# A change to a kernel

A Trainium2 kernel in Tile. Each change is traced through the code before it is run; then its result is given, and at the end why.

## The inputs

From the reference program:

~~~python
D_MODEL = 2048
BATCH = 1
SEQ = 256
DEPTH = 1
CHUNK = 64
D_MIX = D_MODEL
D_CONV = D_MIX // 2
D_SSM = D_MIX - D_CONV
CONV_WIDTH = 31
SSM_GROUP = 16
SSM_GROUPS = D_SSM // SSM_GROUP
SSM_STATE = 64
N_MEM = 256
MEM_HEADS = 4
MEM_HEAD_DIM = D_MODEL // MEM_HEADS
PEER_HEADS = 8
PEER_KEYS = 128
PEER_EXPERTS = PEER_KEYS * PEER_KEYS
PEER_DKEY = 128
PEER_HALF = PEER_DKEY // 2
PEER_TOPK = 16
PEER_BLOCK = 128
EPS = 1e-6
kernel_name = "hybrid_conv_s5_peer_memxattn"
F32 = jnp.float32
~~~

The reference program's inputs, by name, type and shape:

~~~text
x: float32 [1, 256, 2048]
mem: float32 [1, 256, 2048]
norm_mix_g: float32 [1, 2048]
w_in: float32 [1, 2048, 3072]
conv_w: float32 [1, 31, 1024]
conv_b: float32 [1, 1024]
conv_ln_g: float32 [1, 1024]
conv_ln_b: float32 [1, 1024]
ssm_lam_re: float32 [1, 64, 64]
ssm_lam_im: float32 [1, 64, 64]
ssm_log_dt: float32 [1, 64]
ssm_b_re: float32 [1, 64, 64, 16]
ssm_b_im: float32 [1, 64, 64, 16]
ssm_c_re: float32 [1, 64, 16, 64]
ssm_c_im: float32 [1, 64, 16, 64]
ssm_d: float32 [1, 1024]
ssm_glu_w: float32 [1, 1024, 1024]
grp_norm_conv_g: float32 [1, 1024]
grp_norm_ssm_g: float32 [1, 1024]
w_out: float32 [1, 2048, 2048]
norm_mem_g: float32 [1, 2048]
mem_norm_g: float32 [1, 2048]
w_q_mem: float32 [1, 2048, 2048]
w_kv_mem: float32 [1, 2048, 4096]
w_o_mem: float32 [1, 2048, 2048]
norm_ffn_g: float32 [1, 2048]
peer_w_q: float32 [1, 2048, 1024]
peer_keys: float32 [1, 8, 2, 128, 64]
peer_u: float32 [1, 16384, 2048]
peer_v: float32 [1, 16384, 2048]
final_norm_g: float32 [2048]
~~~

## The kernel

This version passes the check below. Parts that the changes do not touch are left out, as marked.

~~~python
import math
from contextlib import ExitStack
import concourse.bass as bass
import concourse.tile as tile
from concourse import mybir
from concourse.masks import make_identity
from concourse._compat import with_exitstack
F32 = mybir.dt.float32
F32R = mybir.dt.float32r
BF16 = mybir.dt.bfloat16
I32 = mybir.dt.int32
U32 = mybir.dt.uint32
AF = mybir.ActivationFunctionType
ALU = mybir.AluOpType
AX = mybir.AxisListType
PSUM = bass.MemoryType.PSUM
DRAM = bass.MemoryType.DRAM
P = 128
T = 256
NTT = T // P
D = 2048
KT = D // P
CH = 1024
CQ = CH // P
CW = 31
PAD = CW - 1
KG = 2
AHEAD = 500
S5_AHEAD = 700
NPAIR = 32
NS = 64
NH = 4
HD = D // NH
PH = 8
TOPK = 16
NSLOT = PH * TOPK
NB = 128
EPS = 1e-6
MAGIC = 12582912.0
TWO_PI_HI = 6.28125
TWO_PI_LO = 2.0 * math.pi - 6.28125
NEG = -3.0e38
GATHER_BUFS = 5
KD = 6
DU = KD * P
DG = D - DU
GROUPS = ((1, 1, 2, 2, 2), (2, 2, 2, 2))
GC = 576
GU = 64
DC = D - GC
COLS = [slice(c, min(c + 512, DC)) for c in range(0, DC, 512)]
NCH = len(COLS)
VG_BUFS = 6
VR_BUFS = 4
LRB = 4
NWHOLE = 1
POOL_M = 0
W_IN, W_K, W_V = True, True, True
TAIL_AT = 110
ROUTE_RATE = 2.9
DENSE_RATE = 1.0
BUILD_RATE = 2.9
R_X = "APAV"
R_BY = ("PAAA", "PAVPAPVA")
@with_exitstack
def trunk(ctx, tc, a, out, dbg=None):
    nc = tc.nc
    V, S, G, PE, SY = nc.vector, nc.scalar, nc.gpsimd, nc.tensor, nc.sync
    def bc(ap, shape):
        return ap.to_broadcast(shape)
    consts = ctx.enter_context(tc.tile_pool(name="consts", bufs=1))
    small = ctx.enter_context(tc.tile_pool(name="small", bufs=4))
    dram = ctx.enter_context(tc.tile_pool(name="dram", bufs=1, space=DRAM))
    ident = consts.tile([P, P], F32, name="ident")
    make_identity(nc, ident)
    ones = consts.tile([P, P], F32, name="ones")
    V.memset(ones, 1.0 / CH)
    eps_t = consts.tile([P, 1], F32, name="eps_t")
    V.memset(eps_t, EPS)
    iota = consts.tile([P, T], F32, name="iota")
    G.iota(iota.bitcast(I32), pattern=[[1, T]], base=0, channel_multiplier=0)
    V.tensor_copy(iota, iota.bitcast(I32))
    identb = consts.tile([P, P], BF16, name="identb")
    V.tensor_copy(identb, ident)
    negp = consts.tile([P, 1], F32, name="negp")
    G.iota(negp.bitcast(I32), pattern=[[0, 1]], base=0, channel_multiplier=-1)
    V.tensor_copy(negp, negp.bitcast(I32))
    h_dram = dram.tile([T, D], F32, name="h_dram")
    def split(hi, lo, src):
        S.copy(hi, src)
        V.tensor_sub(lo, src, hi.bitcast(F32))
    def row_bcast(vec):
        return bass.AP(tensor=vec.tensor, offset=vec.offset, ap=[[0, P], [1, D]])
    def rstd_of(dst, ssq, n):
        S.activation(dst, ssq, AF.Sqrt, bias=eps_t[: dst.shape[0]], scale=1.0 / n)
        V.reciprocal(dst, dst)
    def row_rstd(ssq, name):
        r = consts.tile([P, NTT], F32, name=name)
        V.tensor_reduce(r, ssq, axis=AX.X, op=ALU.add)
        rstd_of(r, r, D)
        return r
    wbx = ctx.enter_context(ExitStack())
    uctx = ctx.enter_context(ExitStack())
    with ExitStack() as wctx:
        atx = wctx.enter_context(ExitStack())
        wp = wctx.enter_context(tc.tile_pool(name="wp", bufs=3, side="right"))
        at = atx.enter_context(tc.tile_pool(name="at", bufs=1))
        psm = wctx.enter_context(tc.tile_pool(name="psm", bufs=3, space=PSUM))
        pst = wctx.enter_context(tc.tile_pool(name="pst", bufs=2, space=PSUM))
        def act_tiles(pool=None):
            pool = pool or at
            hi = [pool.tile([P, 4, T], F32R, name=f"aT_hi{j}") for j in range(KT // 4)]
            lo = [pool.tile([P, 4, T], F32R, name=f"aT_lo{j}") for j in range(KT // 4)]
            return hi, lo
        def whole_matmuls(ps, x, raw, j, begin, end, rows_out):
            for i in range(KG):
                k = (j - (KT // KG - NWHOLE)) * KG + i
                first, last = begin and i == 0, end and i == KG - 1
                if rows_out:
                    for tt in range(NTT):
                        PE.matmul(ps[tt], x[:, k, tt * P:(tt + 1) * P], raw[:, i, :], start=first, stop=last)
                else:
                    for cb in range(4):
                        PE.matmul(ps[cb // 2][:, cb % 2, :], raw[:, i, cb * P:(cb + 1) * P], x[:, k, :],
                                  start=first and cb % 2 == 0, stop=last and cb % 2 == 1, skip_group_check=True)
        def linear(x, w, c0, ncol, evac, rows_out, kt=KT, korder=None, pool_lo=False, ahead=AHEAD, whole=None):
            xh, xl = x
            js = korder or range(kt // KG)
            for n, c in enumerate(range(c0, c0 + ncol, 512)):
                ps = [psm.tile([P, 512] if rows_out else [P, 2, T], F32, name="mm", tag="mm") for _ in range(2)]
                for m, j in enumerate(js):
                    with tc.high_priority(offset=ahead):
                        raw = wp.tile([P, KG, 512], F32, name="w_raw", bufs=5)
                        SY.dma_start(raw, w[j * KG * P:(j + 1) * KG * P, c:c + 512].rearrange("(k p) c -> p k c", p=P))
                        full = whole is not None and j >= kt // KG - NWHOLE
                        if full:
                            whole_matmuls(ps, whole, raw, j, m == 0, m == len(js) - 1, rows_out)
                            continue
                        hi = wp.tile([P, KG, 512], F32R, name="w_hi")
                        lo = wp.tile([P, KG, 512], F32R, name="w_lo")
                        S.copy(hi, raw)
                        if pool_lo and m % 2 == POOL_M:
                            G.tensor_sub(raw, raw, hi.bitcast(F32))
                            S.copy(lo, raw)
                        else:
                            V.tensor_sub(lo, raw, hi.bitcast(F32))
                    for i in range(KG):
                        k = j * KG + i
                        first, last = m == 0 and i == 0, m == len(js) - 1 and i == KG - 1
                        ah, al = xh[k // 4][:, k % 4, :], xl[k // 4][:, k % 4, :]
                        if rows_out:
                            for tt in range(NTT):
                                o = ps[tt]
                                ts = slice(tt * P, (tt + 1) * P)
                                PE.matmul(o, ah[:, ts], hi[:, i, :], start=first, stop=False)
                                PE.matmul(o, ah[:, ts], lo[:, i, :], start=False, stop=False)
                                PE.matmul(o, al[:, ts], hi[:, i, :], start=False, stop=last)
                        else:
                            for cb in range(4):
                                o = ps[cb // 2][:, cb % 2, :]
                                wh = hi[:, i, cb * P:(cb + 1) * P]
                                wl = lo[:, i, cb * P:(cb + 1) * P]
                                PE.matmul(o, wh, ah, start=first and cb % 2 == 0, stop=False, skip_group_check=True)
                                PE.matmul(o, wh, al, start=False, stop=False, skip_group_check=True)
                                PE.matmul(o, wl, ah, start=False, stop=last and cb % 2 == 1, skip_group_check=True)
                for half in range(2):
                    evac(n, half, ps[half])
                yield n
        def run(g):
            for _ in g:
                pass
        h1_dram = dram.tile([P, NTT, D], F32, name="h1_dram")
        k_dram = dram.tile([P, KT, T], F32, name="k_dram")
        v_dram = dram.tile([P, NTT, D], F32, name="v_dram")
        with ExitStack() as mctx:
            rows = mctx.enter_context(tc.tile_pool(name="rows", bufs=1))
            mp = mctx.enter_context(tc.tile_pool(name="mp", bufs=1))
            s5w = mctx.enter_context(tc.tile_pool(name="s5w", bufs=2))
            psb = mctx.enter_context(tc.tile_pool(name="psb", bufs=1, space=PSUM))
            def load_norm(src, gain, name):
                ssq = consts.tile([P, NTT, 4], F32, name=f"ssq_{name}")
                x = act_tiles()
                xw = mp.tile([P, NWHOLE * KG, T], F32, name="x_whole")
                for n in range(4):
                    cs_ = slice(512 * n, 512 * n + 512)
                    xc = rows.tile([P, NTT, 512], F32, name="xc", bufs=2)
                    SY.dma_start(xc, src[:, cs_].rearrange("(t p) d -> p t d", p=P))
                    gb = rows.tile([P, 512], F32, name="gb", bufs=2)
                    SY.dma_start(gb, row_bcast(gain)[:, cs_])
                    for tt in range(NTT):
                        junk = rows.tile([P, 512], F32, name="sqj")
                        S.activation(junk, xc[:, tt, :], AF.Square, accum_out=ssq[:, tt, n:n + 1])
                    V.tensor_mul(xc, xc, bc(gb[:, None, :], [P, NTT, 512]))
                    for tt in range(NTT):
                        pt = pst.tile([P, 4, P], F32, name="pt", tag="pt")
                        for i in range(4):
                            PE.transpose(pt[:, i, :], xc[:, tt, i * P:(i + 1) * P], ident)
                        ts = slice(tt * P, (tt + 1) * P)
                        split(x[0][n][:, :, ts], x[1][n][:, :, ts], pt)
                        k0 = max(KT - NWHOLE * KG - 4 * n, 0)
# ... lines 201 to 203 left out
                r8 = small.tile([P, NTT], F32, name="r8")
                V.tensor_scalar(r8, r, float(CH), None, op0=ALU.mult)
                dg = mp.tile([P, NTT, P], F32, name="dg", bufs=1)
                pr = pst.tile([P, T], F32, name="pr", tag="pt")
                for tt in range(NTT):
                    V.tensor_scalar(dg[:, tt, :], ident, r8[:, tt:tt + 1], None, op0=ALU.mult)
                    PE.matmul(pr[:, tt * P:(tt + 1) * P], ones, dg[:, tt, :], start=tt == 0, stop=tt == 1,
                              skip_group_check=True)
                rb = mp.tile([P, T], F32, name="rstd_bc")
                V.tensor_copy(rb, pr)
                return x, xw, r, rb
            def scaled(dst, ps, rb):
                S.copy(dst, ps)
                G.tensor_mul(dst, dst, bc(rb[:, None, :], [P, 2, T]))
            xT, xW, _, rbx = load_norm(a["x"], a["norm_mix_g"], "x")
            uT = mp.tile([P, CQ, T], F32, name="uT")
            run(linear(xT, a["w_in"], 2 * CH, CH, lambda n, half, ps: V.tensor_mul(
                uT[:, 4 * n + 2 * half:4 * n + 2 * half + 2, :], ps, bc(rbx[:, None, :], [P, 2, T])), False, ahead=0))
            lamr = rows.tile([NPAIR, P], F32, name="lamr", tag="gb", bufs=2)
            SY.dma_start(lamr, a["ssm_lam_re"].rearrange("(j w) p -> j (w p)", w=2))
            lami = rows.tile([NPAIR, P], F32, name="lami", tag="gb", bufs=2)
            SY.dma_start(lami, a["ssm_lam_im"].rearrange("(j w) p -> j (w p)", w=2))
            ldt = mp.tile([NPAIR, 2], F32, name="ldt")
            SY.dma_start(ldt, a["ssm_log_dt"].rearrange("(j w) -> j w", w=2))
            dtt = mp.tile([NPAIR, 2], F32, name="dtt")
            S.activation(dtt, ldt, AF.Exp)
            pack = mp.tile([NPAIR, 4, P], F32, name="pack")
            dtb = bc(dtt[:, :, None], [NPAIR, 2, NS])
            V.tensor_copy(pack[:, 0, :], lamr)
            V.tensor_copy(pack[:, 1, :], lami)
# ... lines 234 to 237 left out
            ptp = pst.tile([P, 4, P], F32, name="pt", tag="pt")
            for i in range(4):
                PE.transpose(ptp[:, i, :NPAIR], pack[:, i, :], ident[:NPAIR, :NPAIR])
            lam = mp.tile([P, 4, NPAIR], F32, name="lam")
            V.tensor_copy(lam, ptp[:, :, :NPAIR])
            lr, li, er, ei = (lam[:, i, :] for i in range(4))
            sc = mp.tile([P, 16, NPAIR], F32, name="sc")
            def s(i):
                return sc[:, i, :]
            rad = mp.tile([P, NPAIR], F32, name="rad")
# ... lines 248 to 254 left out
            fh = mp.tile([P, NPAIR], F32R, name="fh")
            S.copy(fh, s(2))
            fl = mp.tile([P, NPAIR], F32, name="fl")
            V.tensor_sub(fl, s(2), fh.bitcast(F32))
            S.activation(s(3), s(2), AF.Sin, scale=6.283185)
            S.activation(s(4), s(2), AF.Sin, scale=math.pi)
            V.tensor_mul(s(5), s(4), s(4))
            V.tensor_scalar(s(5), s(5), -2.0, 1.0, op0=ALU.mult, op1=ALU.add)
# ... lines 263 to 278 left out
            BT = [mp.tile([P, 2, CQ, P], F32R, name=f"BT{i}") for i in range(2)]
            CT = mp.tile([P, 2, CQ, P], F32, name="CT")
            for half in range(2):
                js = slice(half * 16, half * 16 + 16)
                braw = rows.tile([P, 2, 16, 16], F32, name="braw", tag="xc", bufs=2)
                for i, nm in enumerate(("ssm_b_re", "ssm_b_im")):
                    SY.dma_start(braw[:, i], a[nm].rearrange("(j w) p h -> (w p) j h", w=2)[:, js, :])
                bbd = rows.tile([P, 2, 16, 2, 16], F32, name="bbd", tag="xc", bufs=2)
                V.memset(bbd, 0.0)
                tb = rows.tile([P, 2, 16, 16], F32, name="tb", tag="sqj")
                for i, (u, v, op) in enumerate(((cr, ci, ALU.subtract), (ci, cr, ALU.add))):
                    V.tensor_mul(tb[:, 0], braw[:, 0], bc(u[:, js, None], [P, 16, 16]))
                    V.tensor_mul(tb[:, 1], braw[:, 1], bc(v[:, js, None], [P, 16, 16]))
                    for w in range(2):
                        ws = slice(w * NS, (w + 1) * NS)
                        V.tensor_tensor(bbd[ws, i, :, w, :], tb[ws, 0], tb[ws, 1], op=op)
                for i in range(2):
                    pt = pst.tile([P, 4, P], F32, name="pt", tag="pt")
# ... lines 297 to 300 left out
            par_i = mp.tile([P, 1], I32, name="par_i")
            G.iota(par_i, pattern=[[0, 1]], base=0, channel_multiplier=1)
            V.tensor_scalar(par_i, par_i, 4, 1, op0=ALU.logical_shift_right, op1=ALU.bitwise_and)
            par = mp.tile([P, 2], F32, name="par")
            V.tensor_copy(par[:, 1:2], par_i)
            V.tensor_scalar(par[:, 0:1], par[:, 1:2], -1.0, 1.0, op0=ALU.mult, op1=ALU.add)
            for i, nm in enumerate(("ssm_c_re", "ssm_c_im")):
                craw = rows.tile([P, CQ, NS], F32, name="craw", tag="xc", bufs=2)
                SY.dma_start(craw, a[nm].rearrange("(q g) h p -> (g h) q p", q=CQ))
                cbd = rows.tile([P, CQ, 2, NS], F32, name="cbd", tag="xc", bufs=2)
# ... lines 311 to 313 left out
                for hh in range(2):
                    pt = pst.tile([P, 4, P], F32, name="pt", tag="pt")
                    for q in range(4):
                        PE.transpose(pt[:, q, :], cbd[:, hh * 4 + q].rearrange("p w s -> p (w s)"), ident)
                    S.copy(CT[:, i, hh * 4:hh * 4 + 4, :], pt)
            vecs = mp.tile([6 * CQ, P], F32, name="vecs")
            for i, nm in enumerate(("conv_b", "conv_ln_g", "conv_ln_b", "grp_norm_conv_g", "grp_norm_ssm_g",
                                    "ssm_d")):
                SY.dma_start(vecs[i * CQ:(i + 1) * CQ, :], a[nm].rearrange("(q p) -> q p", p=P))
            cw = rows.tile([CW, CH], F32, name="cw", tag="xc", bufs=2)
            SY.dma_start(cw, a["conv_w"])
            pt = pst.tile([P, 4, P], F32, name="pt", tag="pt")
            PE.transpose(pt[:, 0, :6 * CQ], vecs, ident[:6 * CQ, :6 * CQ])
            colv = mp.tile([P, 6, CQ], F32, name="colv")
            V.tensor_copy(colv.rearrange("p a q -> p (a q)"), pt[:, 0, :6 * CQ])
            cwT = mp.tile([P, CQ, CW], F32, name="cwT")
            for hh in range(2):
                pt = pst.tile([P, 4, P], F32, name="pt", tag="pt")
                for q in range(4):
                    qq = hh * 4 + q
                    PE.transpose(pt[:, q, :CW], cw[:, qq * P:(qq + 1) * P], ident[:CW, :CW])
                V.tensor_copy(cwT[:, hh * 4:hh * 4 + 4, :], pt[:, :, :CW])
            iot_c = mp.tile([P, T], F32, name="iot_c")
            V.tensor_scalar(iot_c, iota, -float(P), None, op0=ALU.add)
            cpad = mp.tile([P, CQ, PAD + T], F32, name="cpad")
            V.memset(cpad[:, :, :PAD], 0.0)
            def ev_a(n):
                return lambda _, half, ps: scaled(cpad[:, 4 * n + 2 * half:4 * n + 2 * half + 2, PAD:], ps, rbx)
            def ev_g(n):
                def f(_, half, ps):
                    sg = s5w.tile([P, 2, T], F32, name="sg", tag="sg")
                    scaled(sg, ps, rbx)
                    S.activation(sg, sg, AF.Sigmoid)
                    o = cpad[:, 4 * n + 2 * half:4 * n + 2 * half + 2, PAD:]
                    V.tensor_mul(o, o, sg)
                return f
            def s5_tables(q):
                shp = [P, 4, T]
                v = sn = s5w.tile(shp, F32, name="sn")
                w = s5w.tile(shp, F32, name="ph_w", bufs=1)
                n = cs = s5w.tile(shp, F32, name="cs")
                for i in range(4):
                    S.activation(v[:, i, :], iot_c, AF.Copy, scale=fh.bitcast(F32)[:, 4 * q + i:4 * q + i + 1])
                    S.activation(w[:, i, :], iot_c, AF.Copy, scale=fl[:, 4 * q + i:4 * q + i + 1])
                G.tensor_add(n, v, w)
                G.tensor_scalar(n, n, 1.0, MAGIC, op0=ALU.mult, op1=ALU.add)
# ... lines 360 to 362 left out
                V.tensor_scalar(v, v, 0.5, -0.5, op0=ALU.min, op1=ALU.max)
                S.activation(cs, v, AF.Sin, scale=math.pi)
                S.activation(sn, v, AF.Sin, scale=6.283185)
                S.activation(cs, cs, AF.Square, scale=math.sqrt(2.0))
                S.activation(cs, cs, AF.Copy, scale=-1.0, bias=1.0)
                return sn, cs
            def s5_body(q, tables):
                sn, cs = tables
                shp = [P, 4, T]
                zr = s5w.tile(shp, F32, name="zr", tag="s5a")
                zi = s5w.tile(shp, F32, name="zi", tag="s5b")
                t1 = s5w.tile(shp, F32, name="t1", tag="s5c", bufs=1)
                t2 = s5w.tile(shp, F32, name="t2", tag="s5d", bufs=1)
                uh, ul = (s5w.tile([P, T], F32R, name=nm, bufs=1) for nm in ("uh", "ul"))
                split(uh, ul, uT[:, q, :])
                for hh in range(2):
                    hs = slice(2 * hh, 2 * hh + 2)
                    bu = psb.tile([P, 2, 2, T], F32, name="bu")
                    for i in range(2):
                        for jj in range(2):
                            jl = 2 * hh + jj
                            ps = slice(32 * jl, 32 * jl + 32)
                            for b, x, st, sp in ((0, uh, True, False), (0, ul, False, False), (1, uh, False, True)):
                                PE.matmul(bu[:, jj, i, :], BT[b][ps, i, q, :], x[ps, :], start=st, stop=sp)
                    V.tensor_mul(zr[:, hs], bu[:, :, 0], cs[:, hs])
# ... lines 388 to 397 left out
                t3 = s5w.tile(shp, F32, name="t3", tag="s5c", bufs=1)
                t4 = s5w.tile(shp, F32, name="t4", tag="s5d", bufs=1)
# ... lines 400 to 403 left out
                yp = psb.tile([P, T], F32, name="yp")
# ... lines 405 to 411 left out
            def s5_next():
                q = s5["q"]
                if q < CQ:
                  with tc.high_priority(offset=S5_AHEAD):
                    now = s5["tables"]
                    s5["tables"] = s5_tables(q + 1) if q + 1 < CQ else None
                    s5_body(q, now)
                    s5["q"] = q + 1
# ... lines 420 to 425 left out
            def ev_k(n, half, ps):
                t = s5w.tile([P, 2, T], F32, name="kv_ev", tag="sg")
                scaled(t, ps, rbm)
                SY.dma_start(k_dram[:, 4 * n + 2 * half:4 * n + 2 * half + 2, :], t)
            def ev_v(n, tt, ps):
                t = s5w.tile([P, 512], F32, name="kv_ev", tag="sg")
                S.activation(t, ps, AF.Copy, scale=rstd_e[:, tt:tt + 1])
                SY.dma_start(v_dram[:, tt, 512 * n:512 * n + 512], t)
            for _ in linear(memT, a["w_kv_mem"], 0, D, ev_k, False, pool_lo=True, whole=memW if W_K else None):
                s5_next()
            kv_v = linear(memT, a["w_kv_mem"], D, D, ev_v, True, pool_lo=True, whole=memW if W_V else None)
            run(kv_v)
            for j in range(2):
                z = uT[:, 4 * j:4 * j + 4, :]
                S.activation(z, z, AF.Gelu_apprx_tanh)
            def chan_sum(parts):
                ps = pst.tile([P, T], F32, name="chs", tag="pt")
                for q in range(CQ):
                    PE.matmul(ps, ones, parts[q // 4][:, q % 4, :], start=q == 0, stop=q == CQ - 1)
                return ps
            def squares(src):
                out = []
                for j in range(2):
                    t = s5w.tile([P, 4, T], F32, name="sqh", tag="s5b")
                    S.activation(t, src[:, 4 * j:4 * j + 4, :], AF.Square)
                    out.append(t)
                return out
            def chan_rstd(ps):
                r = mp.tile([P, T], F32, name="ch_r", bufs=2)
                S.activation(r, ps, AF.Sqrt, bias=eps_t, scale=1.0)
                V.reciprocal(r, r)
                return r
            def group_norm(src, col, hi, lo):
                r = chan_rstd(chan_sum(squares(src)))
                for j in range(2):
                    for q in range(4 * j, 4 * j + 4):
                        V.scalar_tensor_tensor(src[:, q, :], src[:, q, :], colv[:, col, q:q + 1], r, op0=ALU.mult,
                                               op1=ALU.mult)
                    split(hi[j], lo[j], src[:, 4 * j:4 * j + 4, :])
            zs = ([s5w.tile([P, 4, T], F32R, name="zh", tag="sn") for _ in range(2)],
                  [s5w.tile([P, 4, T], F32R, name="zl", tag="cs") for _ in range(2)])
            for j in range(2):
                split(zs[0][j], zs[1][j], uT[:, 4 * j:4 * j + 4, :])
            def ev_glu(n, half, ps):
                sg = s5w.tile([P, 2, T], F32, name="sg", tag="sg")
                S.activation(sg, ps, AF.Sigmoid)
                o = uT[:, 4 * n + 2 * half:4 * n + 2 * half + 2, :]
                V.tensor_mul(o, o, sg)
# ... lines 474 to 476 left out
            def ev_half(n, tt, ps):
                t = rows.tile([P, 512], F32, name="xh", tag="xc", bufs=2)
                cs_ = slice(512 * n, 512 * n + 512)
                SY.dma_start(t, a["x"][tt * P:(tt + 1) * P, cs_])
                V.tensor_add(t, t, ps)
                SY.dma_start(h1_dram[:, tt, cs_], t)
            run(linear(yT, a["w_out"], 0, D, ev_half, True, korder=list(range(4, 8))))
            acc = mp.tile([P, CQ, T], F32, name="acc")
            for k in range(CW):
# ... lines 486 to 497 left out
            for q in range(CQ):
                S.activation(acc[:, q, :], acc[:, q, :], AF.Silu, bias=colv[:, 2, q:q + 1],
                             scale=colv[:, 1, q:q + 1])
            group_norm(acc, 3, yT[0][:2], yT[1][:2])
        at2 = wctx.enter_context(tc.tile_pool(name="at2", bufs=1, side="right", reuse_waits="tile"))
        psa = wctx.enter_context(tc.tile_pool(name="psa", bufs=2, space=PSUM))
        with ExitStack() as actx:
            ap_ = actx.enter_context(tc.tile_pool(name="ap", bufs=1, reuse_waits="tile"))
            h = ap_.tile([P, NTT, D], F32, name="h")
            for n in range(4):
                SY.dma_start(h[:, :, 512 * n:512 * n + 512], h1_dram[:, :, 512 * n:512 * n + 512])
            def gained(x, gain, ssq, spill=None):
                gbs = {}
                def ev(n, tt, ps):
                    cs_ = slice(512 * n, 512 * n + 512)
                    if tt == 0:
                        gbs[n] = ap_.tile([P, 512], F32, name="gb", bufs=2)
# ... lines 515 to 517 left out
                    hg = ap_.tile([P, 512], F32, name="hg", bufs=3)
# ... lines 519 to 524 left out
                    junk = ap_.tile([P, 512], F32, name="sqj")
                    S.activation(junk, o, AF.Square, accum_out=ssq[:, tt, n:n + 1])
                    pt = pst.tile([P, 4, P], F32, name="pt", tag="pt")
                    for i in range(4):
                        PE.transpose(pt[:, i, :], hg[:, i * P:(i + 1) * P], ident)
                    ts = slice(tt * P, (tt + 1) * P)
                    split(x[0][n][:, :, ts], x[1][n][:, :, ts], pt)
                return ev
            ssq_m = consts.tile([P, NTT, 4], F32, name="ssq_m")
            hT = act_tiles(at2)
            ev_h = gained(hT, a["norm_mem_g"], ssq_m)
            run(linear(yT, a["w_out"], 0, D, ev_h, True, korder=list(range(4))))
            rstd_m = row_rstd(ssq_m, "rstd_m")
            isc = 1.0 / math.sqrt(HD)
            V.tensor_scalar(rstd_m, rstd_m, isc, None, op0=ALU.mult)
            oT = act_tiles()
            qTs = {}
            terms = ((0, 0), (0, 1), (1, 0))
            def hi_lo(shape, name):
                return [ap_.tile(shape, F32R, name=f"{name}{i}", bufs=1) for i in range(2)]
            def ev_q(hd, half, ps):
                if half == 0:
                    kT = hi_lo([P, 4, T], "kT")
                    vN = hi_lo([P, NTT, HD], "vN")
                    for x, src in ((kT, k_dram[:, 4 * hd:4 * hd + 4, :]), (vN, v_dram[:, :, hd * HD:(hd + 1) * HD])):
                        raw = ap_.tile(list(src.shape), F32, name="kv_raw", bufs=2)
                        SY.dma_start(raw, src)
                        split(*x, raw)
                    qTs[hd] = hi_lo([P, 4, T], "qT"), kT, vN
                qT, kT, vN = qTs[hd]
                split(qT[0][:, 2 * half:2 * half + 2, :], qT[1][:, 2 * half:2 * half + 2, :], ps)
                if half == 0:
                    return
                pT = hi_lo([P, NTT, T], "pT")
                for lt in range(NTT):
                    ls = slice(lt * P, (lt + 1) * P)
                    ss = psa.tile([P, T], F32, name="ss")
                    for k in range(4):
                        for x, y in terms:
                            PE.matmul(ss, qT[x][:, k, ls], kT[y][:, k, :], start=k == 0 and x + y == 0,
                                      stop=k == 3 and x == 1)
                    st = small.tile([P, 4], F32, name="sm_st")
                    V.reduce_max(st[:, 0:1], ss, axis=AX.X)
                    V.tensor_scalar(st[:, 1:2], st[:, 0:1], rstd_m[:, lt:lt + 1], -1.0, op0=ALU.mult, op1=ALU.mult)
                    e = ap_.tile([P, T], F32, name="e", bufs=2)
                    S.activation(e, ss, AF.Exp, bias=st[:, 1:2], scale=rstd_m[:, lt:lt + 1], accum_out=st[:, 2:3])
                    V.reciprocal(st[:, 3:4], st[:, 2:3])
                    V.tensor_scalar(e, e, st[:, 3:4], None, op0=ALU.mult)
                    pt = pst.tile([P, NTT, P], F32, name="ppt", tag="pt")
                    for mt in range(NTT):
                        PE.transpose(pt[:, mt, :], e[:, mt * P:(mt + 1) * P], ident)
                    split(pT[0][:, :, ls], pT[1][:, :, ls], pt)
                for d2 in range(2):
                    po = psa.tile([P, 2, T], F32, name="po", tag="ss")
                    for di in range(2):
                        d0 = (2 * d2 + di) * P
                        for mt in range(NTT):
                            for x, y in terms:
                                PE.matmul(po[:, di, :], vN[x][:, mt, d0:d0 + P], pT[y][:, mt, :],
                                          start=mt == 0 and di == 0 and x + y == 0,
                                          stop=mt == NTT - 1 and di == 1 and x == 1, skip_group_check=True)
                    split(oT[0][hd][:, 2 * d2:2 * d2 + 2, :], oT[1][hd][:, 2 * d2:2 * d2 + 2, :], po)
            kraw = ap_.tile([P, PH, 2, NS], F32, name="kraw")
            for hh in range(PH):
                SY.dma_start(kraw[:, hh], a["peer_keys"][hh].rearrange("s n k -> n s k"))
            kbd = at2.tile([P, PH, 2, P], F32, name="kbd")
            V.memset(kbd, 0.0)
            for g in range(2):
                pt = pst.tile([P, 4, P], F32, name="pt", tag="pt")
                for i in range(4):
                    PE.transpose(pt[:, i, :], kraw[:, 4 * g + i].rearrange("n s k -> n (s k)"), ident)
                V.tensor_copy(kbd[:NS, 4 * g:4 * g + 4, 0, :], pt[:NS])
                V.tensor_copy(kbd[NS:, 4 * g:4 * g + 4, 1, :], pt[NS:])
            run(linear(hT, a["w_q_mem"], 0, D, ev_q, False))
            ssq_f = consts.tile([P, NTT, 4], F32, name="ssq_f")
            fT = act_tiles(at2)
            hg_dram = dram.tile([P, NTT, D], F32, name="hg_dram")
            run(linear(oT, a["w_o_mem"], 0, D, gained(fT, a["norm_ffn_g"], ssq_f, hg_dram), True))
            rstd_f = row_rstd(ssq_f, "rstd_f")
        atx.close()
        ffn = wctx.enter_context(tc.tile_pool(name="ffn", bufs=1, side="right"))
        wb_p = wbx.enter_context(tc.tile_pool(name="wb_p", bufs=1))
        WB = wb_p.tile([P, NB, P], F32, name="WB")
        spare = [NB * P]
        def host(n):
            spare[0] -= n
            return WB.rearrange("p b t -> p (b t)")[:, spare[0]:spare[0] + n]
        rt = uctx.enter_context(tc.tile_pool(name="rt", bufs=1))
        up = uctx.enter_context(tc.tile_pool(name="up", bufs=1))
        gp = uctx.enter_context(tc.tile_pool(name="gp", bufs=GATHER_BUFS))
        hnF = up.tile([P, NTT, DG], F32, name="hnF")
        hnT = up.tile([P, KD, T], F32, name="hnT")
        eqs = [host(2 * TOPK * TOPK) for _ in range(2)]
        cands = host(2 * TOPK * TOPK)
        top_r = [host(n * PH * TOPK) for n in (2, 2, 2, 1, 2, 2)]
        sco = [host(PH * 2 * P).rearrange("p (h s n) -> p h s n", h=PH, s=2) for _ in range(NTT)][::-1]
        free_blocks = spare[0] // P
        def ev_pq(n, half, ps):
            qp = ffn.tile([P, 2, T], F32, name="qp", bufs=2)
            S.copy(qp, ps)
            hh = 4 * n + 2 * half
            for tt in range(NTT):
                ss = psa.tile([P, 2, 2 * P], F32, name="ss")
                for i in range(2):
                    PE.matmul(ss[:, i, :], qp[:, i, tt * P:(tt + 1) * P], kbd[:, hh + i].rearrange("p s n -> p (s n)"),
                              start=i == 0, stop=i == 1, skip_group_check=True)
                S.activation(sco[tt][:, hh:hh + 2].rearrange("p h s n -> p h (s n)"), ss, AF.Copy,
                             scale=rstd_f[:, tt:tt + 1])
        run(linear(fT, a["peer_w_q"], 0, PH * P, ev_pq, False))
        r8 = small.tile([P, NTT], F32, name="r8")
        V.tensor_scalar(r8, rstd_f, float(CH), None, op0=ALU.mult)
        dg = ffn.tile([P, NTT, P], F32, name="dg")
        pr = pst.tile([P, T], F32, name="pr", tag="pt")
        for tt in range(NTT):
            V.tensor_scalar(dg[:, tt, :], ident, r8[:, tt:tt + 1], None, op0=ALU.mult)
            PE.matmul(pr[:, tt * P:(tt + 1) * P], ones, dg[:, tt, :], start=tt == 0, stop=tt == 1,
                      skip_group_check=True)
        rbf = ffn.tile([P, T], F32, name="rbf")
        S.copy(rbf, pr)
        for n in range((KD + 3) // 4):
            w = min(KD - 4 * n, 4)
            o = hnT[:, 4 * n:4 * n + w, :]
            G.tensor_add(o, fT[0][n].bitcast(F32)[:, :w, :], fT[1][n].bitcast(F32)[:, :w, :])
            G.tensor_mul(o, o, bc(rbf[:, None, :], [P, w, T]))
        for tt in range(NTT):
            part = hnF[:, tt, :]
            SY.dma_start(part, hg_dram[:, tt, DU:])
            S.activation(part, part, AF.Copy, scale=rstd_f[:, tt:tt + 1])
    class Route:
        def __init__(self, tt):
            self.tt = tt
            self.mx, self.ix, self.ixf = (x.rearrange("p (h s k) -> p h s k", h=PH, s=2) for x in top_r[:3])
            self.pos = top_r[3].rearrange("p (h k) -> p h k", h=PH).bitcast(U32)
            self.ab, self.abf = (x.rearrange("p (s h k) -> p s h k", s=2, h=PH) for x in top_r[4:])
            self.ix, self.ab = self.ix.bitcast(U32), self.ab.bitcast(U32)
            self.tm = rt.tile([P, PH, TOPK], F32, name="tm", bufs=2)
            self.II = rt.tile([P, 2, PH, TOPK], F32, name="II", bufs=2)
            self.idx = rt.tile([P, PH, TOPK], I32, name="idx", bufs=2)
            self.uidx = rt.tile([P, PH, TOPK], I32, name="uidx", bufs=2)
            self.act = rt.tile([P, NSLOT], F32, name="act", bufs=2)
        def top16(self, vals, m16, i16):
            V.max(m16[:, 0:8], vals)
            yield
            V.max_index(i16[:, 0:8], m16[:, 0:8], vals)
            yield
            V.match_replace(vals, m16[:, 0:8], vals, NEG)
            yield
            V.max(m16[:, 8:16], vals)
            yield
            V.max_index(i16[:, 8:16], m16[:, 8:16], vals)
            yield
        def heads(self, g):
            start = sum(GROUPS[self.tt][:g])
            return start, GROUPS[self.tt][g]
        def group(self, g):
            h0, GH = self.heads(g)
            hs = slice(h0, h0 + GH)
            mx, ix, ixf, ab, abf, II, pos = self.mx, self.ix, self.ixf, self.ab, self.abf, self.II, self.pos
            for hh in range(h0, h0 + GH):
                for sd in range(2):
                    yield from self.top16(sco[self.tt][:, hh, sd, :], mx[:, hh, sd, :], ix[:, hh, sd, :])
            V.tensor_copy(ixf[:, hs], ix[:, hs])
            cand = cands[:, :GH * TOPK * TOPK].rearrange("p (h c) -> p h c", h=GH)
            for i in range(GH):
                hh = h0 + i
                shp = [P, TOPK, TOPK]
                V.tensor_tensor(cand[:, i, :].rearrange("p (x y) -> p x y", x=TOPK),
                                bc(mx[:, hh, 0, :, None], shp), bc(mx[:, hh, 1, None, :], shp), op=ALU.add)
                yield
                yield from self.top16(cand[:, i, :], self.tm[:, hh, :], pos[:, hh, :])
            V.tensor_scalar(ab[:, 0, hs], pos[:, hs], 4, None, op0=ALU.logical_shift_right)
            V.tensor_scalar(ab[:, 1, hs], pos[:, hs], 15, None, op0=ALU.bitwise_and)
            V.tensor_copy(abf[:, :, hs], ab[:, :, hs])
            for sd in range(2):
                eq = eqs[sd][:, :GH * TOPK * TOPK].rearrange("p (h k x) -> p h k x", h=GH, k=TOPK)
                shp = [P, GH * TOPK, TOPK]
                V.tensor_tensor(eq.rearrange("p h k x -> p (h k) x"),
                                bc(abf[:, sd, hs].rearrange("p h k -> p (h k)")[:, :, None], shp),
                                bc(iota[:, None, :TOPK], shp), op=ALU.is_equal)
                yield
                G.tensor_mul(eq, eq, bc(ixf[:, hs, sd, None, :], [P, GH, TOPK, TOPK]))
                yield
                V.tensor_reduce(II[:, sd, hs], eq, axis=AX.X, op=ALU.add)
                yield
            V.scalar_tensor_tensor(self.idx[:, hs], II[:, 0, hs], float(P), II[:, 1, hs], op0=ALU.mult, op1=ALU.add)
            V.tensor_scalar(self.uidx[:, hs], self.idx[:, hs], float(D // GU), float(DU // GU), op0=ALU.mult,
                            op1=ALU.add)
        def gates(self):
            gate = rt.tile([P, PH, TOPK], F32, name="gate")
            gs = rt.tile([P, 2, PH], F32, name="gs")
            V.tensor_sub(gate, self.tm, bc(self.tm[:, :, 0:1], [P, PH, TOPK]))
            S.activation(gate, gate, AF.Exp)
            yield
            V.tensor_reduce(gs[:, 0], gate, axis=AX.X, op=ALU.add)
            V.reciprocal(gs[:, 1], gs[:, 0])
            V.tensor_mul(gate, gate, bc(gs[:, 1, :, None], [P, PH, TOPK]))
            V.tensor_scalar(vidx[self.tt], self.idx.rearrange("p h k -> p (h k)"), float(D // GU), float(DC // GU),
                            op0=ALU.mult, op1=ALU.add)
            self.i2b = rt.tile([P, NSLOT], BF16, name="i2b", bufs=2)
            S.copy(self.i2b, self.II[:, 1].rearrange("p h k -> p (h k)"))
            yield
            pt = psu.tile([P, 3, P], F32, name="ptc", tag="pw")
# ... lines 727 to 729 left out
            self.tr = lr_p.tile([P, 3, P], F32, name="tr", bufs=2)
            S.copy(self.tr, pt)
            self.cT = lr_p.tile([P, P], F32, name="cT", bufs=2)
            self.dn = lr_p.tile([P, P], F32, name="dn", bufs=2)
            yield
        def act_rows(self):
            pt = psu.tile([P, P], F32, name="ptc", tag="pw")
            PE.transpose(pt, self.act, ident)
            self.aT = lr_p.tile([P, P], F32, name="aT", bufs=2)
            S.copy(self.aT, pt)
        def weigh(self, ts):
            dn = self.dn[:, ts]
            V.tensor_add(dn, dn, self.aT[:, ts])
            S.activation(dn, dn, AF.Gelu_apprx_tanh)
            V.tensor_mul(self.cT[:, ts], dn, self.tr[:, 0, ts])
        def coefs(self):
            pt = psu.tile([P, P], F32, name="ptc", tag="pw")
            PE.transpose(pt, self.cT, ident)
            S.copy(coef[self.tt], pt)
        def dots(self, g, each):
            table = a["peer_u"].rearrange("e (q c) -> (e q) c", c=GU)
            h0, GH = self.heads(g)
            for hh in range(h0, h0 + GH):
                for k in range(TOPK):
                    u = gp.tile([P, DG], F32, name="u")
                    G.indirect_dma_start(out=u, out_offset=None, in_=table,
                                         in_offset=bass.IndirectOffsetOnAxis(ap=self.uidx[:, hh, k:k + 1], axis=0))
                    j = hh * TOPK + k
                    V.scalar_tensor_tensor(u, u, 1.0, hnF[:, self.tt, :], op0=ALU.mult, op1=ALU.mult,
                                           accum_out=self.act[:, j:j + 1])
                    each()
    coef = [consts.tile([P, NSLOT], F32, name=f"coef{tt}") for tt in range(NTT)]
    vidx = [consts.tile([P, NSLOT], I32, name=f"vidx{tt}") for tt in range(NTT)]
    wa_p = ctx.enter_context(tc.tile_pool(name="wa_p", bufs=1, side="right", reuse_waits="tile"))
    lr_x = ctx.enter_context(ExitStack())
    lr_p = lr_x.enter_context(tc.tile_pool(name="lr_p", bufs=LRB, side="right", reuse_waits="tile"))
    psx = ctx.enter_context(ExitStack())
    psu = psx.enter_context(tc.tile_pool(name="psu", bufs=2, space=PSUM))
    W = [wa_p.tile([P, NB, P], F32, name="WA"), WB]
    def dense():
        for b in range(NB):
            if b == free_blocks - free_blocks % 2:
                run(routing)
            raw = lr_p.tile([P, DU], F32, name="raw", bufs=4)
            SY.dma_start(raw, a["peer_u"][b * P:(b + 1) * P, :DU])
            pt = psu.tile([P, KD, P], F32, name="ut")
            for k in range(KD):
                PE.transpose(pt[:, k, :], raw[:, k * P:(k + 1) * P], ident)
            ut = lr_p.tile([P, KD, P], F32, name="ut", bufs=2)
            S.copy(ut, pt)
            if b % 2 == 0:
                ps = psu.tile([P, 2, T], F32, name="sy")
            for k in range(KD):
                PE.matmul(ps[:, b % 2, :], ut[:, k, :], hnT[:, k, :], start=k == 0 and b % 2 == 0,
                          stop=k == KD - 1 and b % 2 == 1, skip_group_check=True)
            if b % 2:
                for tt in range(NTT):
                    S.copy(W[tt][:, b - 1:b + 1, :], ps[:, :, tt * P:(tt + 1) * P])
            yield
    def one_hot(R, i1T, t, by):
        if by == "P":
            G.tensor_scalar(R, iota[:, :P], i1T[:, t:t + 1], 1.0, op0=ALU.is_equal, op1=ALU.mult)
        elif by == "A":
            S.activation(R, iota[:, :P], AF.Abs, bias=i1T[:, t:t + 1], scale=-1.0)
            S.activation(R, R, AF.Relu, bias=1.0, scale=-1.0)
        else:
            V.tensor_scalar(R, iota[:, :P], i1T[:, t:t + 1], None, op0=ALU.is_equal)
    def extract(route, g):
        R = lr_p.tile([P, 4, P], F32, name="R", tag="raw", bufs=4)
        pb = psu.tile([P, 4, P], F32, name="pb", tag="ut")
        for i in range(4):
            PE.matmul(pb[:, i, :], bc(identb[:, 4 * g + i:4 * g + i + 1], [P, P]), route.i2b, start=i == 0, stop=i == 3,
                      skip_group_check=True)
            one_hot(R[:, i, :], route.tr[:, 1], 4 * g + i, R_X[i])
        yield
        E = lr_p.tile([P, 4, P], F32, name="E", tag="ut", bufs=2)
        S.activation(E, pb, AF.Abs, bias=negp[:, 0:1], scale=1.0)
        S.activation(E, E, AF.Relu, bias=1.0, scale=-1.0)
        yield
        y = psu.tile([P, 4, P], F32, name="y", tag="sy")
        for i in range(4):
            PE.matmul(y[:, i, :], E[:, i, :], W[route.tt][:, :, 4 * g + i], start=i == 0, stop=i == 3,
                      skip_group_check=True)
        yield
        for i in range(4):
            junk = lr_p.tile([P, P], BF16, name="junk", bufs=1)
# ... lines 816 to 819 left out
    def build(route, g, R=None, by=None):
        i1T, i2T = route.tr[:, 1], route.tr[:, 2]
        if by:
            R = lr_p.tile([P, 4, P], F32, name="R", tag="raw", bufs=4)
        pw = psu.tile([P, 4, P], F32, name="pw")
        for i in range(4):
            t = 4 * g + i
            L = lr_p.tile([P, P], F32, name="L")
            if by:
                one_hot(R[:, i, :], i1T, t, by[t % len(by)])
            V.tensor_scalar(L, iota[:, :P], i2T[:, t:t + 1], route.cT[:, t:t + 1], op0=ALU.is_equal, op1=ALU.mult)
            PE.matmul(pw[:, i, :], L, R[:, i, :], start=i == 0, stop=i == 3, skip_group_check=True)
            if i % 2:
                yield
# ... lines 834 to 836 left out
    def route_all():
        for tt in range(NTT):
            if tt:
                routes[tt] = Route(tt)
            for g in range(len(GROUPS[tt])):
                yield from routes[tt].group(g)
                ready.add((tt, g))
    class Pace:
        def __init__(self, gen, rate):
            self.gen, self.rate, self.due = gen, rate, 0.0
        def __call__(self):
            self.due += self.rate
            while self.due >= 1.0:
                self.due -= 1.0
                next(self.gen, None)
    def settle():
# ... lines 853 to 857 left out
        for g in range(P // 4):
            R = yield from extract(r, g)
            r.weigh(slice(4 * g, 4 * g + 4))
            if last:
                yield from build(r, *last)
# ... lines 863 to 875 left out
    def each_a():
        for p in paces:
            p()
# ... lines 879 to 890 left out
    routes[1].act_rows()
    routes[1].weigh(slice(0, P))
    for g in range(P // 4):
        run(build(routes[1], g, by=R_BY[1]))
    routes[1].coefs()
    uctx.close()
    vraw_p = ctx.enter_context(tc.tile_pool(name="vraw_p", bufs=VR_BUFS, reuse_waits="tile"))
    psx.close()
    lr_x.close()
    pacc_a = ctx.enter_context(tc.tile_pool(name="pacc_a", bufs=1, space=PSUM, reuse_waits="tile"))
    vs = ctx.enter_context(tc.tile_pool(name="vs", bufs=2, reuse_waits="tile"))
    vg = ctx.enter_context(tc.tile_pool(name="vg", bufs=VG_BUFS, reuse_waits="tile"))
    pacc_b = ctx.enter_context(tc.tile_pool(name="pacc_b", bufs=1, space=PSUM, reuse_waits="tile"))
    acc = [p.tile([P, NCH, 512], F32, name="acc") for p in (pacc_a, pacc_b)]
    accg = [vs.tile([P, GC], F32, name=f"accg{tt}", bufs=1) for tt in range(NTT)]
    for tt in range(NTT):
        SY.dma_start(accg[tt], h_dram[tt * P:(tt + 1) * P, DC:])
    def gathered():
        table = a["peer_v"].rearrange("e (q c) -> (e q) c", c=GU)
        for tt in range(NTT):
            for j in range(NSLOT):
                v = vg.tile([P, GC], F32, name="v")
                G.indirect_dma_start(out=v, out_offset=None, in_=table,
                                     in_offset=bass.IndirectOffsetOnAxis(ap=vidx[tt][:, j:j + 1], axis=0))
                V.scalar_tensor_tensor(accg[tt], v, coef[tt][:, j:j + 1], accg[tt], op0=ALU.mult, op1=ALU.add)
                yield
    def used(tt, i):
        b = 8 + i * (D // P)
        return W[tt][:, b:b + D // P, :].rearrange("p b t -> p (b t)")
    h3, sq = ([used(tt, i) for tt in range(NTT)] for i in range(2))
    gF = used(0, 2)
    def load_tail():
        SY.dma_start(gF, row_bcast(a["final_norm_g"]))
        for tt in range(NTT):
            SY.dma_start(h3[tt][:, :DC], h_dram[tt * P:(tt + 1) * P, :DC])
    gathering = gathered()
    done = 0
    for b in range(NB):
        if b == TAIL_AT:
            load_tail()
        wh = vs.tile([P, NTT, P], F32R, name="wh")
        wl = vs.tile([P, NTT, P], F32R, name="wl")
        for tt in range(NTT):
            split(wh[:, tt, :], wl[:, tt, :], W[tt][:, b, :])
        vr = vraw_p.tile([P, DC], F32, name="vr")
        SY.dma_start(vr, a["peer_v"][b * P:(b + 1) * P, :DC])
        vh = vs.tile([P, DC], F32R, name="vh")
        vl = vs.tile([P, DC], F32R, name="vl")
        split(vh, vl, vr)
        for tt in range(NTT):
# ... lines 941 to 948 left out
    for tt in range(NTT):
        st = small.tile([P, NCH + 3], F32, name="rms_st")
# ... lines 951 to 958 left out
        rstd_of(st[:, NCH + 2:NCH + 3], st[:, NCH + 1:NCH + 2], D)
        for c, cs_ in enumerate([slice(DC, D)] + COLS):
            if c % 2:
                S.activation(sq[tt][:, cs_], h3[tt][:, cs_], AF.Copy, scale=st[:, NCH + 2:NCH + 3])
            else:
                V.tensor_scalar(sq[tt][:, cs_], h3[tt][:, cs_], st[:, NCH + 2:NCH + 3], None, op0=ALU.mult)
            SY.dma_start(out[tt * P:(tt + 1) * P, cs_], sq[tt][:, cs_])
_SHAPES = {
    "x": (T, D), "mem": (T, D), "norm_mix_g": (D,), "w_in": (D, 3 * CH), "conv_w": (CW, CH), "conv_b": (CH,),
    "conv_ln_g": (CH,), "conv_ln_b": (CH,), "ssm_lam_re": (64, NS), "ssm_lam_im": (64, NS), "ssm_log_dt": (64,),
    "ssm_b_re": (64, NS, 16), "ssm_b_im": (64, NS, 16), "ssm_c_re": (64, 16, NS), "ssm_c_im": (64, 16, NS),
    "ssm_d": (CH,), "ssm_glu_w": (CH, CH), "grp_norm_conv_g": (CH,), "grp_norm_ssm_g": (CH,), "w_out": (D, D),
    "norm_mem_g": (D,), "mem_norm_g": (D,), "w_q_mem": (D, D), "w_kv_mem": (D, 2 * D), "w_o_mem": (D, D),
    "norm_ffn_g": (D,), "peer_w_q": (D, PH * P), "peer_keys": (PH, 2, P, NS), "peer_u": (P * P, D),
    "peer_v": (P * P, D), "final_norm_g": (D,),
}
def kernel(**inputs):
# ... lines 976 to 980 left out
    for name, shape in _SHAPES.items():
        arr = np.ascontiguousarray(inputs[name]).reshape(shape)
        arrays[f"in_{name}"] = arr
        aps[name] = nc.dram_tensor(f"in_{name}", shape, F32, kind="ExternalInput").ap()
    out = nc.dram_tensor("out_0", (T, D), F32, kind="ExternalOutput").ap()
    with tile.TileContext(nc, schedule_with_timeline_sim=True) as tc:
        trunk(tc, aps, out)
    r = run_bass_kernel_spmd(nc, [arrays], core_ids=[0])
    return r.results[0]["out_0"].reshape(1, T, D)
~~~

## The check

Each version is built for the chip and then run in the instruction-level simulator with its race detector on. The run must end, and the outputs must be finite and agree with the reference within bounds. A version can fail by a data race, a semaphore race, a deadlock, NaN or inf, wrong values, a read of memory that it has not written, or a refusal by the build. The simulator fills memory that was never written with NaN and refuses most reads of bytes that still belong to an earlier tile. Tile gives a tile its slot at its first write; tiles of one tag take their slots in the order in which the code first writes them, while other ready work may be reordered; a deadlock over slots is found when the kernel is built. The race detector takes semaphore waits and drains, with what follows from them, as order. Queue order serves between TensorE's matmuls and transposes, except in the row-tile case below; on another engine it does not order a compute instruction's write after an earlier compute instruction's read, whatever the distance. It also counts as data races, when nothing orders them, two engines on one PSUM bank and 32-partition quadrant, reads included; two matmuls from different row tiles of one tiling mode into one bank and quadrant; and two Pool instructions in which different Q7 cores both read or both write the same 16 partitions, the cores being counted from each operand's start partition. A wait on an engine's compute instruction covers its earlier compute instructions. Most reads of SBUF or PSUM bytes last written under another tensor's name are refused, padding included.

## Change 1, to the kernel above

~~~diff
--- before.py
+++ after.py
@@ -41,7 +41,7 @@
 TWO_PI_LO = 2.0 * math.pi - 6.28125
 NEG = -3.0e38
 GATHER_BUFS = 5
-KD = 6
+KD = 5
 DU = KD * P
 DG = D - DU
 GROUPS = ((1, 1, 2, 2, 2), (2, 2, 2, 2))
@@ -587,14 +587,12 @@
             kraw = ap_.tile([P, PH, 2, NS], F32, name="kraw")
             for hh in range(PH):
                 SY.dma_start(kraw[:, hh], a["peer_keys"][hh].rearrange("s n k -> n s k"))
-            kbd = at2.tile([P, PH, 2, P], F32, name="kbd")
-            V.memset(kbd, 0.0)
+            kT8 = at2.tile([P, PH, P], F32, name="kT8")
             for g in range(2):
                 pt = pst.tile([P, 4, P], F32, name="pt", tag="pt")
                 for i in range(4):
                     PE.transpose(pt[:, i, :], kraw[:, 4 * g + i].rearrange("n s k -> n (s k)"), ident)
-                V.tensor_copy(kbd[:NS, 4 * g:4 * g + 4, 0, :], pt[:NS])
-                V.tensor_copy(kbd[NS:, 4 * g:4 * g + 4, 1, :], pt[NS:])
+                V.tensor_copy(kT8[:, 4 * g:4 * g + 4, :], pt)
             run(linear(hT, a["w_q_mem"], 0, D, ev_q, False))
             ssq_f = consts.tile([P, NTT, 4], F32, name="ssq_f")
             fT = act_tiles(at2)
@@ -624,22 +622,24 @@
             S.copy(qp, ps)
             hh = 4 * n + 2 * half
             for tt in range(NTT):
-                ss = psa.tile([P, 2, 2 * P], F32, name="ss")
+                ss = psa.tile([P, 2, 2, P], F32, name="ss")
                 for i in range(2):
-                    PE.matmul(ss[:, i, :], qp[:, i, tt * P:(tt + 1) * P], kbd[:, hh + i].rearrange("p s n -> p (s n)"),
-                              start=i == 0, stop=i == 1, skip_group_check=True)
-                S.activation(sco[tt][:, hh:hh + 2].rearrange("p h s n -> p h (s n)"), ss, AF.Copy,
+                    for sd in range(2):
+                        ks = slice(sd * NS, sd * NS + NS)
+                        PE.matmul(ss[:, i, sd, :], qp[ks, i, tt * P:(tt + 1) * P], kT8[ks, hh + i, :],
+                                  start=i + sd == 0, stop=i + sd == 2, skip_group_check=True)
+                S.activation(sco[tt][:, hh:hh + 2], ss, AF.Copy,
                              scale=rstd_f[:, tt:tt + 1])
         run(linear(fT, a["peer_w_q"], 0, PH * P, ev_pq, False))
         r8 = small.tile([P, NTT], F32, name="r8")
         V.tensor_scalar(r8, rstd_f, float(CH), None, op0=ALU.mult)
-        dg = ffn.tile([P, NTT, P], F32, name="dg")
+        dg = ffn.tile([P, NTT, P], F32, name="dg", tag="rbf")
         pr = pst.tile([P, T], F32, name="pr", tag="pt")
         for tt in range(NTT):
             V.tensor_scalar(dg[:, tt, :], ident, r8[:, tt:tt + 1], None, op0=ALU.mult)
             PE.matmul(pr[:, tt * P:(tt + 1) * P], ones, dg[:, tt, :], start=tt == 0, stop=tt == 1,
                       skip_group_check=True)
-        rbf = ffn.tile([P, T], F32, name="rbf")
+        rbf = ffn.tile([P, T], F32, name="rbf", tag="qp", bufs=2)
         S.copy(rbf, pr)
         for n in range((KD + 3) // 4):
             w = min(KD - 4 * n, 4)
~~~

### Trace

1. The hunks in order.
- `KD` 6 to 5: `DU` 768 to 640, `DG` 1280 to 1408; touches `hnF`, `hnT`, `u`, `uidx`, and `raw`, `pt`, `ut` in `dense`.
- `kbd` [128,8,2,128] and its memset become `kT8` [128,8,128] in `at2`; one full copy from `pt` replaces two half copies.
- `ev_pq`: `ss` becomes [128,2,2,128] in `psa`; two matmuls with K=128, N=256 become four with K=64, N=128; new start and stop flags; the activation takes 4-D operands.
- `dg` gets tag "rbf" in `ffn`.
- `rbf` gets tag "qp", `bufs=2`.

2. `KD = 5`, indices. `uidx = idx * (D // GU) + DU // GU` is idx*32 + 10, so the gather starts at column 640 of the expert row and takes `DG` = 1408 = 22*64 elements, ending at column 2048. For the last expert, 16383*32 + 10 + 22 = 524288, exactly the table's row count. The values stay below 2^24. `hnF` loads `hg_dram[:, tt, DU:]`, 1408 wide, matching `u`. The `hnT` loop: `(5 + 3) // 4` = 2 trips; n=0 has w=4 and writes blocks 0..3, n=1 has w=1 and writes block 4 from `fT[.][1][:, :1, :]`, columns 512..639. The dense part covers 0..639, the gathered part 640..2047, with no gap and no overlap.

3. `KD = 5`, space. Per partition: `u` grows 128*4 = 512 B times 5 buffers = 2560 B; `hnF` grows 2*512 = 1024 B; `hnT` shrinks 256*4 = 1024 B. Tag "raw" in `lr_p` goes from 3072 to 2560 B, still above `R` at 2048 B, times 4 saves 2048 B; tag "ut" likewise times 2 saves 1024 B. `kT8` is 4096 B against 8192 B. The retagged `rbf` drops one 1024 B slot. The SBUF total cannot be formed, since some tiles are in lines left out, but growth is small. PSUM tag "ut" is 2560 B, still two banks; each transpose `pt[:, k, :]` writes 512 B at k*512, k=4 opening the second bank, none crossing a boundary.

4. `kT8`, who writes it. `kraw[:, h]` is [n=128, (s k)=128]; the transpose puts (s k) on partitions, so partitions 0..63 hold side 0 and 64..127 hold side 1, keys along the free axis. g=0 writes heads 0..3, g=1 heads 4..7, all 128 partitions, by `V.tensor_copy(kT8[:, 4 * g:4 * g + 4, :], pt)`. Every byte is written under the name `kT8` before `ev_pq`. The removed memset guarded only the zero blocks of `kbd`, which no longer exist. VectorE reads PSUM and writes SBUF, which is legal.

5. `ev_pq`, values and flags. n=0, half=0: hh=0; n=1, half=0: hh=4; last n=1, half=1: hh=6, so `hh + i` ends at 7. `ss` is 512 fp32 = 2048 B, one bank, as before. For each tt the four matmuls are:
- (i=0, sd=0): operands on partitions 0..63, columns 0..127, start.
- (0,1): partitions 64..127, columns 128..255.
- (1,0): partitions 0..63, columns 256..383.
- (1,1): partitions 64..127, columns 384..511, stop.

Does a later matmul accumulate onto stale data? The Trainium skill, "PSUM — Partial Sum Buffer", states that the first flag clears the written-bits of the whole bank on the quadrants written, here all four since M=128, and that later matmuls overwrite where bits are clear. The columns are disjoint, so run one after another each writes q_half · keys_side, the same product the block-diagonal form gave. `sco[tt][:, hh:hh + 2]` is [128,2,2,128], equal in shape to `ss`. The arithmetic holds.

6. `ev_pq`, tiling. `ks = slice(sd * NS, sd * NS + NS)` slices both `qp` and `kT8`, so both operands start at partition 0 for sd=0 and partition 64 for sd=1, with K=64. The Trainium skill, "TensorE: Matmul & The Clock Gate", states that the row tile position follows the operands' start partition, at 0/32/64/96, and that matmuls in distinct row groups run concurrently, starting a few nanoseconds apart. Start 64 is legal, so the build has no operand ground to refuse. Matmuls (0,0) and (0,1) have the same size, K=64 and M=128, hence one tiling mode, and sit in row tiles 0 and 64. Both write partitions 0..127 of the one bank of `ss`, so they share all four quadrants.

7. What orders (0,0) before (0,1)? They are adjacent on the TensorE queue with no instruction between. Both read `qp`, written once by `S.copy(qp, ps)`, and `kT8`, finished long before. The waits for these inputs and for the slot of `ss` are met at (0,0); (0,1) needs nothing new. Their outputs are disjoint columns, so no data dependency links them. Tile gives two TensorE instructions queue order only, and the check excludes queue order across row tiles. The Trainium skill, "PSUM — Partial Sum Buffer", states that different row tiles may not access one bank at the same time, that software has to synchronize them, and that disjoint addresses in the bank and quadrant still collide. The pairs (0,1)-(1,0) and (1,0)-(1,1) are the same case. The conflict stands on the first call, n=0, half=0, tt=0, on every schedule.

8. Does the passing code contradict this? `s5_body` also uses row tiles, `ps = slice(32 * jl, 32 * jl + 32)`, into `bu[:, jj, i, :]`. `bu` is [128,2,2,256]: jj steps 512 fp32, one whole bank, so jj=0 is bank 0 and jj=1 bank 1. Within one `bu` each row tile owns its bank. The passing form avoids exactly what the new `ss` does. The old `ev_pq` used K=128 from partition 0, one row tile.

9. Tags. `dg` is the only tile with tag "rbf" now, because `rbf` carries tag "qp"; it has one 1024 B slot to itself. Had both shared it, `rbf` would still follow the last read of `dg` through `pr`. `rbf`, 1024 B, joins `qp`, 2048 B, with equal `bufs=2`. Four `qp` tiles are written first (2 n times 2 halves); `rbf` is fifth and needs a slot freed by the third `qp` or the fourth. Their readers are the `ev_pq` matmuls, which precede the `pr` matmuls in the code and depend on nothing from `rbf`. No cycle forms. `S.copy(rbf, pr)` writes all 256 columns before `G.tensor_mul` reads them, and the read stays within them.

10. Parts of `dense`, `extract`, `build`, `gates` and `settle` are left out; nothing here rests on them.

11. Weighing. Indices, space, the `kT8` writes and the tags close. The one fault found is the row-tile bank conflict of steps 6 and 7, met at the first `ev_pq` call, before anything that `KD` alters in `dense` or `dots` runs, and certain on every schedule. The printed lines give no ground for a refusal at build. The forecast is a data race between matmuls (0,0) and (0,1) in the bank of `ss`.

Verdict before the run: it fails with a data race (chance of passing: 5 in 100).

### Result

The version failed with a data race.

~~~text
PsumBankConflict: PSUM bank conflict (core 0): PE WRITE(ss_7970) and the earlier PE WRITE(ss_7970) both use PSUM bank 5, partitions 0-31, and nothing orders them: the earlier instruction is PE instruction #4813 and engine PE is only synchronized with PE instructions through #4803. PSUM collision: two Tensor Engine matmuls from different row tiles (stationary operands at SBUF partitions 0 and 64, tiling mode 64x128) write the same PSUM bank quadrant (partitions 0-127 and 0-127) without ordering. The PE array runs different row tiles of one tiling mode concurrently; on trn2 this is NRT error 1004 (PSUM_COLLISION) at 4 or more fp32 columns per matmul and silently wrong sums at 1-2 columns.
Prior Instruction I-7971 :  PE Matmult wait:S[Activation_49]>=535 out=[dt.float32@ss_7970_set:[[512, 128], [1, 128]]] in=[dt.float32@kT8_5609_set:[[1024, 64], [1, 128]], dt.float32@qp_7968_set:[[512, 64], [1, 128]]] start_tensor_calc=True stop_tensor_calc=False tile_size=(64, 128) tile_position=(0, 0) 
Current Instruction I-7972 :  PE Matmult out=[dt.float32@ss_7970_set+128:[[512, 128], [1, 128]]] in=[dt.float32@kT8_5609_set+65536:[[1024, 64], [1, 128]], dt.float32@qp_7968_set+32768:[[512, 64], [1, 128]]] start_tensor_calc=False stop_tensor_calc=False tile_size=(64, 128) tile_position=(64, 0) 
~~~

## Trying a fix

Steps 6 and 7 found this fault: I-7971 is matmul (0,0), stationary operand at partition 0, and I-7972 is (0,1), at partition 64, both writing `ss_7970` in PSUM bank 5. Here each row tile can have its own bank, or a wait or an explicit drain before sharing one.

~~~diff
--- before.py
+++ after.py
@@ -623,12 +623,12 @@
             hh = 4 * n + 2 * half
             for tt in range(NTT):
-                ss = psa.tile([P, 2, 2, P], F32, name="ss")
-                for i in range(2):
-                    for sd in range(2):
-                        ks = slice(sd * NS, sd * NS + NS)
-                        PE.matmul(ss[:, i, sd, :], qp[ks, i, tt * P:(tt + 1) * P], kT8[ks, hh + i, :],
-                                  start=i + sd == 0, stop=i + sd == 2, skip_group_check=True)
-                S.activation(sco[tt][:, hh:hh + 2], ss, AF.Copy,
-                             scale=rstd_f[:, tt:tt + 1])
+                for sd in range(2):
+                    ks = slice(sd * NS, sd * NS + NS)
+                    ss = psa.tile([P, 2, P], F32, name="ss")
+                    for i in range(2):
+                        PE.matmul(ss[:, i, :], qp[ks, i, tt * P:(tt + 1) * P], kT8[ks, hh + i, :],
+                                  start=i == 0, stop=i == 1, skip_group_check=True)
+                    S.activation(sco[tt][:, hh:hh + 2, sd, :], ss, AF.Copy,
+                                 scale=rstd_f[:, tt:tt + 1])
         run(linear(fT, a["peer_w_q"], 0, PH * P, ev_pq, False))
         r8 = small.tile([P, NTT], F32, name="r8")
~~~

Each side now has its own `ss`, and `psa` has two one-bank slots. A slot passes to another side only after the activation that read it, which followed its matmuls, so row tiles 0 and 64 are ordered there. Both sides of `sco` are still filled. SBUF is unchanged, and PSUM stays at two banks for `psa`. The remaining risk is a later fault from `KD = 5` or the retagged tiles, which the first run never reached. Chance of passing: 90 in 100.

The patched version passed the check.

The run confirms that the patched version meets the whole check, `KD = 5` and the retags included, though no run tested those hunks alone; it was not run on a chip. The patch cures the fault: sides that may overlap write different banks, and a reused bank waits for its reader. It gives up one activation per `tt` for two, and `psa` now holds the two sides of one `tt` instead of two whole `tt` tiles.

## Why change 1 failed

The deciding rule stands in the message and in the page that step 7 cites: different row tiles of one tiling mode may not write one bank and quadrant at once, and software has to order them. The two agree. Before the change, the K=128 matmuls on `kbd` all started at partition 0, so `ss` saw a single row tile.

A run on the chip would be harmed too: at 128 columns per matmul the skill page and the message give error 1004 (not run).

The trace in hindsight. Steps 6 and 7 decided it and hold: they predicted the pair of matmuls that the message reports. The result settles that the build accepts K=64 operands at partition 64 and that no wait separated the two matmuls. The patched version keeps `KD = 5`, `kT8` and both retags, which agrees with steps 2, 3, 4 and 9 in the simulator. Step 3 left the SBUF total unformed because of left-out lines; the build settled that it fits. The trace named no second fault, and the last run showed none. Step 10 is wrong in one name, on which nothing turned: the lines of `dense` are all printed.

To carry over. When a change splits a matmul into matmuls of smaller K whose operands start in different row tiles, as at partitions 0 and 64 here, check which PSUM bank and quadrants each writes. Row tiles of one tiling mode that nothing orders and that write a common quadrant need separate PSUM banks, which a PSUM tile for each gives, because disjoint columns and TensorE queue order do not separate such row tiles within one bank and quadrant.
